# A change to a kernel

A Trainium2 kernel in Tile. Each change is traced through the code before it is run; then its result is given, and at the end why.

## The inputs

From the reference program:

~~~python
D_MODEL = 1024
BATCH = 1
SEQ = 1024
DEPTH = 1
DEC_BATCH = 8
DEC_SEQ = 8
PAST_LEN = 4096
PAGE_SIZE = 128
POOL_WINDOWS = (2, 4, 8, 16)
N_POOL_GROUPS = len(POOL_WINDOWS)
POOL_WIDTH = D_MODEL // 2
POOL_GROUP_DIM = POOL_WIDTH // N_POOL_GROUPS
POOL_STATE = max(POOL_WINDOWS) - 1
ATTN_PATTERNS = ((128, 1), (512, 4), (2048, 16))
N_ATTN_GROUPS = len(ATTN_PATTERNS)
HEAD_DIM = 64
HEADS_PER_GROUP = 4
N_HEADS = N_ATTN_GROUPS * HEADS_PER_GROUP
QKV_WIDTH = N_HEADS * HEAD_DIM
ATTN_OUT_WIDTH = HEADS_PER_GROUP * HEAD_DIM
GATE_WIDTH = D_MODEL
IN_SPLITS = (POOL_WIDTH, POOL_WIDTH + QKV_WIDTH, POOL_WIDTH + 2 * QKV_WIDTH,
             POOL_WIDTH + 3 * QKV_WIDTH, POOL_WIDTH + 3 * QKV_WIDTH + GATE_WIDTH)
IN_WIDTH = POOL_WIDTH + 3 * QKV_WIDTH + 2 * GATE_WIDTH
D_FF = 4 * D_MODEL
QBLOCK = 128
EPS = 1e-6
F32 = jnp.float32
kernel_name = 'gated_pool_dilated_attn_decoder_step'
_drawn_inputs = setup_inputs
def setup_inputs(seed: int = 0) -> dict:
    key = jax.random.key(seed)
    ks = jax.random.split(key, 20)
    nrm = lambda k, shape, sc: jax.random.normal(k, shape, F32) * sc
    return {
        'x_prompt': nrm(ks[0], (BATCH, SEQ, D_MODEL), 1.0),
        'x_sample': nrm(ks[1], (DEC_BATCH, DEC_SEQ, D_MODEL), 1.0),
        'state_pool': nrm(ks[2], (DEPTH, DEC_BATCH, POOL_STATE, POOL_WIDTH), 1.0),
        'cache_kv1': nrm(ks[3], (DEPTH, DEC_BATCH, min(ATTN_PATTERNS[0][0], PAST_LEN), 2, HEADS_PER_GROUP, HEAD_DIM), 1.0),
        'cache_kv2': nrm(ks[4], (DEPTH, DEC_BATCH, min(ATTN_PATTERNS[1][0], PAST_LEN), 2, HEADS_PER_GROUP, HEAD_DIM), 1.0),
        'cache_kv3': nrm(ks[5], (DEPTH, DEC_BATCH, min(ATTN_PATTERNS[2][0], PAST_LEN), 2, HEADS_PER_GROUP, HEAD_DIM), 1.0),
        'ln1': 1.0 + nrm(ks[6], (DEPTH, D_MODEL), 0.02),
        'w_in': nrm(ks[7], (DEPTH, D_MODEL, IN_WIDTH), D_MODEL ** -0.5),
        'q_norm': 1.0 + nrm(ks[8], (DEPTH, N_HEADS, HEAD_DIM), 0.02),
        'k_norm': 1.0 + nrm(ks[9], (DEPTH, N_HEADS, HEAD_DIM), 0.02),
        'pool_lin': nrm(ks[10], (DEPTH, N_POOL_GROUPS, POOL_GROUP_DIM, POOL_GROUP_DIM), POOL_GROUP_DIM ** -0.5),
        'pool_scale': 1.0 + nrm(ks[11], (DEPTH, POOL_WIDTH), 0.02),
        'w_pa': nrm(ks[12], (DEPTH, POOL_WIDTH, D_MODEL), POOL_WIDTH ** -0.5),
        'w_pb': nrm(ks[13], (DEPTH, ATTN_OUT_WIDTH, D_MODEL), ATTN_OUT_WIDTH ** -0.5),
        'w_o': nrm(ks[14], (DEPTH, D_MODEL, D_MODEL), D_MODEL ** -0.5),
        'ln2': 1.0 + nrm(ks[15], (DEPTH, D_MODEL), 0.02),
        'w_up': nrm(ks[16], (DEPTH, D_MODEL, D_FF), D_MODEL ** -0.5),
        'w_down': nrm(ks[17], (DEPTH, D_FF, D_MODEL), D_FF ** -0.5),
    }
def setup_inputs(seed=0):
    import zlib
    import numpy as np
    out = dict(_drawn_inputs(seed))
    spreads = {}
    factors = {'ln1': 2.726, 'q_norm': 8.0, 'k_norm': 3.852, 'pool_scale': 5.874, 'ln2': 9.881}
    for name, (base, spread) in spreads.items():
        noise = np.random.default_rng([zlib.crc32(name.encode()), seed]).standard_normal(out[name].shape)
        drawn = base * np.exp(spread * noise) if base else spread * noise
        out[name] = __import__('jax').numpy.asarray(drawn.astype(out[name].dtype))
    for name, factor in factors.items():
        out[name] = (out[name] * factor).astype(out[name].dtype)
    return out
~~~

## The kernel

This version passes the check below. Parts that the changes do not touch are left out, as marked.

~~~python
from contextlib import ExitStack
import concourse.bass as bass
import concourse.tile as tile
from concourse import mybir
from concourse._compat import with_exitstack
F32 = mybir.dt.float32
F32R = mybir.dt.float32r
AF = mybir.ActivationFunctionType
ALU = mybir.AluOpType
AX = mybir.AxisListType
PSUM = bass.MemoryType.PSUM
DRAM = bass.MemoryType.DRAM
P = 128
D = 1024
SEQ = 1024
NB, NT = 8, 8
TOK = SEQ + NB * NT
KD = D // P
CH = 384
# ... lines 20 to 23 left out
DIL = (1, 4, 16)
HD = 64
KPC = 4
LOWP = -1500
@with_exitstack
def decoder_step(ctx, tc, i, o):
    nc = tc.nc
    v_, s_, g_, t_ = nc.vector, nc.scalar, nc.gpsimd, nc.tensor
    dma = nc.sync.dma_start
# ... lines 33 to 38 stand in the diff
    off = [0]
    def take(n):
# ... lines 41 to 47 stand in the diff
    wqs = cp.tile([P, 6], F32, name="wqs")
    xms = cp.tile([P, 9], F32, name="xms")
# ... lines 50 to 55 left out
    wp = pool("w")
    throttle = []
    def split(dst_hi, dst_lo, src):
        ins = s_.activation(dst_hi, src, AF.Copy)
        v_.tensor_tensor(dst_lo, src, dst_hi.bitcast(F32), op=ALU.subtract)
# ... lines 61 to 69 stand in the diff
            ins = split(wt[:, 0, a:a + 512], wt[:, 1, a:a + 512], raw)
        throttle.append(ins)
        return wt
    def by_k(wt, kb=KD):
# ... lines 74 to 85 left out
    amix_d = [dp.tile([P, 4, 2, CH], F32, name=f"amix_d{c}") for c in range(3)]
    attn_d = [dp.tile([P, 2, 2, CH], F32, name=f"attn_d{c}") for c in range(3)]
    mix_d = [[dp.tile([P, 2, 6 - 4 * j, CH], F32, name=f"mix_d{c}_{j}") for j in range(2)] for c in range(3)]
    rb_d = dp.tile([P, TOK], F32, name="rb_d")
# ... lines 90 to 103 stand in the diff
        return rb
    dma(cols, i["cols"])
    ctx.enter_context(tc.manual_schedule(engines={mybir.EngineType.PE}))
    pb, pb2, psm, psm2 = ExitStack(), ExitStack(), ExitStack(), ExitStack()
    pa, px = ExitStack(), ExitStack()
    sp1 = psm.enter_context(tc.tile_pool(name="smp1", bufs=1, side="right", reuse_waits="tile"))
    xp = pa.enter_context(tc.tile_pool(name="pooling", bufs=1, side="right", reuse_waits="tile"))
    xq = px.enter_context(tc.tile_pool(name="xp", bufs=1, reuse_waits="tile"))
    ps = px.enter_context(tc.tile_pool(name="ps_a", bufs=1, space=PSUM))
    rb_s = xp.tile([P, TOK], F32, name="rb_s")
# ... lines 114 to 120 stand in the diff
    def split_x(c, k):
        c0, n = CHUNKS[c]
        hi, lo = (act[s][k][:, c0:c0 + n] for s in range(2))
        s_.activation(hi, xs[c, k], AF.Copy, scale=ln1[:, k:k + 1])
        v_.scalar_tensor_tensor(lo, xs[c, k], ln1[:, k:k + 1], hi.bitcast(F32), op0=ALU.mult, op1=ALU.subtract)
    def first(j):
# ... lines 127 to 129 left out
    L = 15 + SEQ
    LS = L + NB * 23
    exts = {}
    def pool_input(ja, wt, c, hooks=(None, None)):
# ... lines 134 to 140 left out
    def pool_evac(ja, c, pts):
        c0, n = CHUNKS[c]
        for m in range(2):
            ext = exts[2 * ja + m]
            npr = min(n, SEQ - c0)
            s_.copy(ext[:, 15 + c0:15 + c0 + npr], pts[m][:, :npr])
            if npr < n:
# ... lines 148 to 154 stand in the diff
    dma(cst, i["consts"])
    lin = xp.tile([P, 4, P], F32, name="lin")
    dma(lin, i["lin"])
    v_.tensor_scalar(wqs, wqc, HD ** -0.5, None, op0=ALU.mult)
    open_ext(0)
# ... lines 160 to 166 stand in the diff
                t_.matmul(rt[b][:w], xs[c, k][:, b * P:b * P + w], ones[:, :1], start=(k == 0), stop=(k == KD - 1))
# ... lines 168 to 173 left out
    def x_scale(c):
        c0, n = CHUNKS[c]
        rb = bcast(rtok[:, 3 * c:3 * c + 3], n, xq, ps, f"x{c}")
# ... lines 177 to 202 left out
    def pooling(g):
        ext = exts[g]
        smp = ext[:, L:].rearrange("p (b t) -> p b t", b=NB)
        v_.tensor_tensor(ext[:, 15:L], ext[:, 15:L], rb_s[:, :SEQ], op=ALU.mult)
        v_.tensor_tensor(smp[:, :, 15:], smp[:, :, 15:], rb_s[:, SEQ:].rearrange("p (t b) -> p b t", b=NB), op=ALU.mult)
        dma_st(o["pool_prompt"][g], ext[:, SEQ:SEQ + 15])
# ... lines 209 to 220 stand in the diff
        v_.scalar_tensor_tensor(smp[:, :, 15:], cur[:, L:].rearrange("p (b t) -> p b t", b=NB)[:, :, 15:], 1.0 / w,
                                smp[:, :, 15:], op0=ALU.mult, op1=ALU.subtract)
        return a, smp[:, :, 15:].rearrange("p b t -> p t b")
    def pool_branch():
        for g in range(4):
            dp_, ds_ = pooling(g)
# ... lines 227 to 238 stand in the diff
                dma_st(amix_d[c][:, g, :, :n], st[:, :, :n].bitcast(F32))
    ap1 = pb.enter_context(tc.tile_pool(name="att1", bufs=1, reuse_waits="tile"))
    ps = pb.enter_context(tc.tile_pool(name="ps_b", bufs=1, space=PSUM, reuse_waits="tile"))
    osm = sp1.tile([P, 3, 4, 66], F32, name="osm")
    active, waiting, cool = [], [], [0]
    done = set()
    def start(gen, tag, now=False):
        def run():
            yield from gen
            done.add(tag)
        if now:
            r = run()
            next(r)
            active.append(r)
        else:
            waiting.append(run())
    def step():
        for r in list(active):
            if next(r, True):
                active.remove(r)
        cool[0] -= 1
        if waiting and cool[0] <= 0:
            r = waiting.pop(0)
            if not next(r, True):
                active.append(r)
            cool[0] = 2
# ... lines 265 to 284 stand in the diff
                    hs = slice(h * HD, (h + 1) * HD)
                    if j == 0:
# ... lines 287 to 311 stand in the diff
                    rows = slice(e * HD, (e + 1) * HD)
# ... lines 313 to 354 stand in the diff
        v_.tensor_tensor(w, e, den, op=ALU.mult)
        v_.tensor_reduce(mm, w.rearrange("p g h -> p h g"), axis=AX.X, op=ALU.add)
        v_.reciprocal(mm, mm)
        v_.tensor_tensor(e, e, mm.unsqueeze(1).to_broadcast([P, 3, 4]), op=ALU.mult)
        return e
    def weigh(oc, e):
        for g in range(3):
            v_.tensor_tensor(oc[g], oc[g], e[:, g, :].unsqueeze(2).to_broadcast([P, 4, HD]), op=ALU.mult)
# ... lines 363 to 369 stand in the diff
    def split_ps(hi, lo, src):
# ... lines 371 to 378 stand in the diff
            dma(lv, src[:, 512:])
        else:
            for q in range(2):
                src = qkv_d[2][q].rearrange("(n r) c -> r n c", r=8)[r]
# ... lines 383 to 385 left out
    def strided_attention(g, r, h=0):
# ... lines 387 to 390 left out
        keys = []
        for j, (ld, lv) in enumerate(blocks):
            own = j == len(blocks) - 1
# ... lines 394 to 401 stand in the diff
            dst = o_d[2].rearrange("(n r) c -> r n c", r=8)[r]
        dma_st(dst, oc)
    prev0 = {}
    def local_attention(b, qkv, vt):
        name = f"g0b{b}"
# ... lines 407 to 436 stand in the diff
                        ap=[[512, NT * NB], [DIL[2] * NB * 512, KPC], [1, 256]])
            dma(t[64 * hf:64 * hf + 64], a)
# ... lines 439 to 452 stand in the diff
        nm = osm[:, g, :, 64]
        v_.tensor_reduce(nm, sc.rearrange("p i h -> p h i"), axis=AX.X, op=ALU.max, negate=True)
        v_.tensor_tensor(sc, sc, nm.unsqueeze(1).to_broadcast([P, 65, 4]), op=ALU.add)
        s_.activation(sc, sc, AF.Exp)
        v_.tensor_reduce(osm[:, g, :, 65], sc.rearrange("p i h -> p h i"), axis=AX.X, op=ALU.add)
        acc = osm[:, g, :, :64]
# ... lines 459 to 469 left out
    def sample_shared_keys(g, qkv):
        R = DIL[g]
        U = NT // R
        mask = (ms0, ms1)[g]
# ... lines 474 to 492 stand in the diff
                    dst = qS[rows, :, h // 2, :].rearrange("p b (u r h) -> p b u r h", u=U, r=R)[:, :, :, r, h]
# ... lines 494 to 518 stand in the diff
                v_.memset(pT, 0.0)
# ... lines 520 to 552 stand in the diff
                s_.activation(e, e, AF.Exp)
                v_.tensor_tensor(w, e, den, op=ALU.mult)
                v_.tensor_reduce(mm, w.rearrange("p g h -> p h g"), axis=AX.X, op=ALU.add)
                yield
        v_.reciprocal(mm, mm)
        v_.tensor_tensor(e, e, mm.unsqueeze(1).to_broadcast([P, 3, 4]), op=ALU.mult)
        weigh([osm[:, g, :, :64] for g in range(3)], e)
# ... lines 560 to 566 stand in the diff
    for g in range(2):
# ... lines 568 to 579 left out
    for g in (2, 1, 0):
        if g == 1:
            assert "p" in done
# ... lines 583 to 592 stand in the diff
        dma_st(o[f"kv{g + 1}_sample"][W - NT:].rearrange("t b c -> (t b) c"), qkv[:64, 256:])
        dma_st(new_d[g].rearrange("t b c -> (t b) c"), qkv[:64])
        if g == 2:
# ... lines 596 to 602 stand in the diff
        if g == 1:
# ... lines 604 to 608 left out
        for b in range(8):
            t0 = b * P
            name = f"{g}_{b}"
            qkv, vt = qkv_block(g, wts, b, name, False)
            if SEQ - t0 <= WIN[g]:
# ... lines 614 to 617 left out
                else:
                    dma_st(dst[:, :256], qkv[:, 256:512])
                    dma_st(dst[:, 256:], vt)
            if g > 0:
                dma_st(qkv_d[g][b // 4][t0 % 512:t0 % 512 + P], qkv)
            else:
                start(local_attention(b, qkv, vt), (0, b), now=True)
            if g == 1 and b == 3:
                for r in range(4):
                    start(strided_attention(1, r, 0), (1, r, 0))
            for _ in range(3 if g == 2 else 1):
                own_step(1)
            if g == 0 and b == 4:
                while (2, "own") not in done:
                    own_step(1)
                start(sample_finish(), "s", now=True)
                assert {(0, "s"), (1, "s")} <= done
    while "s" not in done:
        step()
    psm2.close()
    psm.close()
    pc = ExitStack()
    gp = pc.enter_context(tc.tile_pool(name="gates", bufs=1, side="right", reuse_waits="tile"))
    rb_g = gp.tile([P, TOK], F32, name="rb_g")
    dma(rb_g, rb_d)
    units = [(c, m) for c in range(3) for m in range(2)]
    def gate(x, d, c, m, wt, bufs):
# ... lines 645 to 651 stand in the diff
        return t
    for d in range(4):
        wga = by_k(panel(i["w_in"][11 + d], f"ga{d}"))
        sga = [gate("a", d, c, m, wga, 6) for c, m in units]
        if d == 0:
            while active or waiting:
# ... lines 658 to 660 left out
            abp = pc.enter_context(tc.tile_pool(name="ab", bufs=1, reuse_waits="tile"))
            psc = pc.enter_context(tc.tile_pool(name="ps_c", bufs=1, space=PSUM, reuse_waits="tile"))
# ... lines 663 to 668 left out
        for u, (c, m) in enumerate(units):
            n = CHUNKS[c][1]
# ... lines 671 to 684 stand in the diff
    yp = pool("y", reuse_waits="tile")
# ... lines 686 to 688 left out
    hp = pd.enter_context(tc.tile_pool(name="h", bufs=1, side="right", reuse_waits="tile"))
    ps = pd.enter_context(tc.tile_pool(name="ps_d", bufs=1, space=PSUM, reuse_waits="tile"))
# ... lines 691 to 694 left out
    sqa = [hp.tile([P, n], F32, name=f"sqa{c}") for c, (c0, n) in enumerate(CHUNKS)]
    hms = hp.tile([P, 9], F32, name="hms")
# ... lines 697 to 703 stand in the diff
        for b, w in ((slice(0, n // P), P), (slice(n // P, 3), n % P)):
# ... lines 705 to 708 left out
    def norm_scale(c):
        c0, n = CHUNKS[c]
        rb = bcast(hr[:, 3 * c:3 * c + 3], n, hp, ps, f"h{c}")
        s_.copy(rbh[:, c0:c0 + n], rb[:, :n])
    todo = []
# ... lines 714 to 720 stand in the diff
                po = acc_tile(f"ph{kk}_{c}")
                gemm(po[:, :n], KD, lambda s, k: wt[:, s, k, m * P:(m + 1) * P], lambda s, k: act[s][k][:, c0:c0 + n])
                v_.tensor_tensor(y[kk][:, c0:c0 + n], po[:, :n], xr[:, m, :n], op=ALU.add)
# ... lines 724 to 730 stand in the diff
                    todo.pop(0)()
# ... lines 732 to 739 left out
    fp = None
    for f in range(NG):
        wt = by_k(panel(i["w_up"][f], f"u{f}"))
        zz = []
        for c, (c0, n) in enumerate(CHUNKS):
# ... lines 745 to 751 left out
            if fp is None:
# ... lines 753 to 763 stand in the diff
                v_.tensor_tensor(z[:, m, 1, :n], q[:, :n], z[:, m, 0, :n].bitcast(F32), op=ALU.subtract)
# ... lines 765 to 771 stand in the diff
                if f == NG - 1:
                    dma_st(o["yT"][k * P:(k + 1) * P, c0:c0 + n], yc)
    shifts = []
    for g, rows in ((2, 60), (1, 63), (0, 60)):
        src, dst = i[f"cache_kv{g + 1}"], o[f"kv{g + 1}_sample"]
# ... lines 777 to 784 left out
def _constants(np):
    q, k = np.arange(128)[:, None], np.arange(128)[None, :]
    z = lambda ok: np.where(ok, 0.0, NEG)
    parts = [
# ... lines 789 to 795 stand in the diff
    ]
    t, h, j = (q // 4) % 8, q % 4, np.arange(136)[None, :]
    for r in (1, 4):
        new = j - 128
        ok = np.where(j < 128, j * r + t % r >= t, (new <= t) & ((t - new) % r == 0))
        parts.append(z(ok))
    parts += [
        (np.arange(4)[None, :] == h) * 1.0,
    ]
    return np.ascontiguousarray(np.concatenate(parts, axis=1).astype(np.float32))
_OUTS = {
    "yT": (1024, 1088), "pool_prompt": (4, 128, 15), "pool_sample": (4, 128, 8, 15),
# ... lines 808 to 862 left out
    for name, shape in _OUTS.items():
# ... lines 864 to 868 left out
~~~

## The check

Each version is built for the chip and then run in the instruction-level simulator with its race detector on. The run must end, and the outputs must be finite and agree with the reference within bounds. A version can fail by a data race, a semaphore race, a deadlock, NaN or inf, wrong values, a read of memory that it has not written, or a refusal by the build. The simulator fills memory that was never written with NaN and refuses most reads of bytes that still belong to an earlier tile. Tile gives a tile its slot at its first write; tiles of one tag take their slots in the order in which the code first writes them, while other ready work may be reordered; a deadlock over slots is found when the kernel is built. The race detector takes semaphore waits and drains, with what follows from them, as order. Queue order serves between TensorE's matmuls and transposes, except in the row-tile case below; on another engine it does not order a compute instruction's write after an earlier compute instruction's read, whatever the distance. It also counts as data races, when nothing orders them, two engines on one PSUM bank and 32-partition quadrant, reads included; two matmuls from different row tiles of one tiling mode into one bank and quadrant; and two Pool instructions in which different Q7 cores both read or both write the same 16 partitions, the cores being counted from each operand's start partition. A wait on an engine's compute instruction covers its earlier compute instructions. Most reads of SBUF or PSUM bytes last written under another tensor's name are refused, padding included.

## Change 1, to the kernel above

~~~diff
--- before.py
+++ after.py
@@ -33,6 +33,10 @@
     dma_st = nc.sync.dma_start
     def pool(name, bufs=1, **kw):
         return ctx.enter_context(tc.tile_pool(name=name, bufs=bufs, **kw))
+    turn = {}
+    def rr(p, shape, dt, name, tag, bufs):
+        n = turn[p, tag] = turn.get((p, tag), -1) + 1
+        return p.tile(shape, dt, name=name, tag=f"{tag}.{n % bufs}", bufs=1)
     cp = pool("const")
     cst = cp.tile([P, i["consts"].shape[1]], F32, name="cst")
     cols = cp.tile([P, i["cols"].shape[1]], F32, name="cols")
@@ -41,7 +45,7 @@
         r = cst[:, off[0]:off[0] + n]
         off[0] += n
         return r
-    ident, m1, m3, swap, halves, hmask, icnt, ms0, ms1, hsel = (take(n) for n in (128, 256, 128, 128, 64, 1, 15, 136, 136, 4))
+    ident, m1, m3, halves, hmask, icnt, ms0, ms1, hsel = (take(n) for n in (128, 256, 128, 64, 1, 15, 136, 136, 4))
     ln1, ln2, pscale, wqc = cols[:, 0:8], cols[:, 8:16], cols[:, 16:20], cols[:, 20:26]
     ones = cp.tile([P, P], F32, name="ones")
     mhalf = cp.tile([P, 8], F32, name="mhalf")
@@ -61,9 +65,9 @@
         return ins
     def panel(src, name, between=None):
         n = src.shape[1]
-        wt = wp.tile([P, 2, 2048], F32R, name=f"w_{name}", tag="w", bufs=3)
+        wt = rr(wp, [P, 2, 2048], F32R, name=f"w_{name}", tag="w", bufs=3)
         for a in range(0, n, 512):
-            raw = wp.tile([P, 512], F32, name=f"raw_{name}_{a}", tag="raw", bufs=4)
+            raw = rr(wp, [P, 512], F32, name=f"raw_{name}_{a}", tag="raw", bufs=4)
             dma(raw, src[:, a:a + 512])
             if between is not None:
                 between(a // 512)
@@ -90,14 +94,17 @@
     new_d = [dp.tile([NT, NB, 768], F32, name=f"new_d{g}") for g in range(3)]
     so_d = [dp.tile([NT, NB, 4, 66], F32, name=f"so_d{g}") for g in range(2)]
     acc_p = pool("acc", space=PSUM)
-    def acc_tile(name):
-        return acc_p.tile([P, 512], F32, name=name, tag="acc", bufs=4)
+    BANK = {"q": 0, "k": 1, "v": 2, "m": 3}
+    def bank(kind, name):
+        return acc_p.tile([P, 512], F32, name=name, tag=f"acc.{BANK[kind]}", bufs=1)
+    def acc_tile(name, tag="acc", bufs=4):
+        return rr(acc_p, [P, 512], F32, name, tag, bufs)
     def bcast(r, n, pool_sb, pool_ps, tag):
-        dg = pool_sb.tile([P, 3, P], F32, name=f"dg_{tag}", tag="dg", bufs=1)
+        dg = pool_sb.tile([P, 3, P], F32, name=f"dg_{tag}", tag="dg")
         for b in range(3):
             m = min(P, n - b * P)
             v_.tensor_scalar(dg[:m, b, :m], ident[:m, :m], r[:m, b:b + 1], None, op0=ALU.mult)
-        rb = pool_ps.tile([P, CH], F32, name=f"rb_{tag}", tag="rb", bufs=1)
+        rb = pool_ps.tile([P, CH], F32, name=f"rb_{tag}", tag="rb")
         for b in range(3):
             m = min(P, n - b * P)
             t_.matmul(rb[:, b * P:b * P + m], ones[:m], dg[:m, b, :m], start=True, stop=True)
@@ -114,7 +121,7 @@
     xs = {}
     def load_x(c, j):
         c0, n = CHUNKS[c]
-        x = xq.tile([P, 2, CH], F32, name=f"xs{c}_{j}", tag="xs", bufs=8)
+        x = rr(xq, [P, 2, CH], F32, name=f"xs{c}_{j}", tag="xs", bufs=8)
         dma(x[:, :, :n], i["xT"][:, 2 * j:2 * j + 2, c0:c0 + n])
         for k in range(2):
             xs[c, 2 * j + k] = x[:, k, :n]
@@ -148,7 +155,7 @@
                 s_.copy(ext[:, L:].rearrange("p (b t) -> p b t", b=NB)[:, :, 15:],
                         pts[m][:, npr:n].rearrange("p (t b) -> p b t", b=NB))
     def open_ext(g):
-        exts[g] = xp.tile([P, LS], F32, name=f"ext{g}", tag="ext", bufs=4)
+        exts[g] = rr(xp, [P, LS], F32, name=f"ext{g}", tag="ext", bufs=4)
         v_.memset(exts[g][:, :15], 0.0)
         dma(exts[g][:, L:].rearrange("p (b t) -> p b t", b=NB)[:, :, :15], i["stateT"][g])
     wt = by_k(panel(i["w_in"][0], "a0", first))
@@ -160,7 +167,7 @@
     open_ext(1)
     def x_sums(c):
         n = CHUNKS[c][1]
-        rt = [ps.tile([P, 1], F32, name=f"rt{c}_{b}", tag="rt", bufs=3) for b in range(3)]
+        rt = [rr(ps, [P, 1], F32, name=f"rt{c}_{b}", tag="rt", bufs=3) for b in range(3)]
         for k in range(KD):
             for b in range(3):
                 w = min(P, n - b * P)
@@ -209,12 +216,12 @@
         dma_st(o["pool_sample"][g], smp[:, :, 8:])
         cur, w = ext, 1
         for st in range(g + 1):
-            nxt = xp.tile([P, LS], F32, name=f"win{g}_{st}", tag="win", bufs=2)
+            nxt = rr(xp, [P, LS], F32, name=f"win{g}_{st}", tag="win", bufs=2)
             lo = 2 * w - 1
             v_.tensor_tensor(nxt[:, lo:], cur[:, lo:], cur[:, lo - w:LS - w], op=ALU.add)
             cur, w = nxt, 2 * w
         a, ssum = ext[:, 15:L], cur[:, 15:L]
-        fx = xp.tile([P, 15], F32, name=f"fx{g}", tag="fx", bufs=1)
+        fx = xp.tile([P, 15], F32, name=f"fx{g}", tag="fx")
         v_.tensor_tensor(fx[:, :w - 1], ssum[:, :w - 1], icnt[:, :w - 1], op=ALU.mult)
         v_.tensor_tensor(a[:, :w - 1], fx[:, :w - 1], a[:, :w - 1], op=ALU.subtract)
         v_.scalar_tensor_tensor(a[:, w - 1:], ssum[:, w - 1:], 1.0 / w, a[:, w - 1:], op0=ALU.mult, op1=ALU.subtract)
@@ -227,12 +234,12 @@
             yield
             for c, (c0, n) in enumerate(CHUNKS):
                 yield
-                pl = acc_tile(f"pl{g}_{c}")
+                pl = bank("m", f"pl{g}_{c}")
                 npr = min(n, SEQ - c0)
                 t_.matmul(pl[:, :npr], lin[:, g, :], dp_[:, c0:c0 + npr], start=True, stop=True)
                 if npr < n:
                     t_.matmul(pl[:, npr:n].rearrange("p (t b) -> p t b", b=NB), lin[:, g, :], ds_, start=True, stop=True)
-                st = sp1.tile([P, 2, CH], F32R, name=f"am{g}_{c}", tag="pc", bufs=2)
+                st = rr(sp1, [P, 2, CH], F32R, name=f"am{g}_{c}", tag="pc", bufs=2)
                 s_.activation(st[:, 0, :n], pl[:, :n], AF.Copy, scale=pscale[:, g:g + 1])
                 v_.scalar_tensor_tensor(st[:, 1, :n], pl[:, :n], pscale[:, g:g + 1], st[:, 0, :n].bitcast(F32),
                                         op0=ALU.mult, op1=ALU.subtract)
@@ -265,20 +272,20 @@
     def qkv_block(g, wts, blk, name, sample):
         n = NB * NT if sample else P
         cols_ = slice(blk * P, blk * P + n)
-        qkv = ap1.tile([P, 768], F32, name=f"qkv{name}", tag="qkv", bufs=2)
+        qkv = rr(ap1, [P, 768], F32, name=f"qkv{name}", tag="qkv", bufs=2)
         vt = qkv[:n, 512:]
         if g == 0 and not sample:
-            vt = ap.tile([P, 256], F32, name=f"v{name}", tag="ldv", bufs=6)
-        sq = ap1.tile([P, HD], F32, name=f"sq{name}", tag="sq", bufs=2)
+            vt = rr(ap, [P, 256], F32, name=f"v{name}", tag="v0", bufs=3)
         for j in range(3):
-            pt = acc_tile(f"p{'qkv'[j]}{name}")
+            pt = bank("qkv"[j], f"p{'qkv'[j]}{name}")
             wt = by_k(wts[j])
             gemm(pt[:n, :256], KD, lambda s, k: act[s][k][:, cols_], lambda s, k: wt[:, s, k, :])
             if j < 2:
-                ms = ap1.tile([P, 4], F32, name=f"ms{name}_{j}", tag="ms", bufs=4)
-                r = ap1.tile([P, 4], F32, name=f"mr{name}_{j}", tag="mr", bufs=4)
+                ms = rr(ap1, [P, 4], F32, name=f"ms{name}_{j}", tag="ms", bufs=4)
+                r = rr(ap1, [P, 4], F32, name=f"mr{name}_{j}", tag="mr", bufs=4)
                 for h in range(4):
-                    s_.activation(sq[:n], pt[:n, h * HD:(h + 1) * HD], AF.Square, accum_out=ms[:n, h:h + 1])
+                    s_.activation(qkv[:n, j * 256 + h * HD:j * 256 + (h + 1) * HD], pt[:n, h * HD:(h + 1) * HD], AF.Square,
+                                  accum_out=ms[:n, h:h + 1])
                 v_.tensor_scalar(ms[:n], ms[:n], 1.0 / HD, xeps[:n, blk:blk + 1], op0=ALU.mult, op1=ALU.add)
                 g_.tensor_tensor(r[:n], ms[:n], mhalf[:n, :4], op=ALU.pow)
                 for h in range(4):
@@ -287,25 +294,26 @@
                         s_.activation(qkv[:n, hs], pt[:n, hs], AF.Copy, scale=r[:n, h:h + 1])
                     else:
                         v_.scalar_tensor_tensor(qkv[:n, 256 + h * HD:256 + (h + 1) * HD], pt[:n, hs], r[:n, h:h + 1],
-                                                wrow[:n, 1, hs], op0=ALU.mult, op1=ALU.mult)
+                                                wrow[:n, hs], op0=ALU.mult, op1=ALU.mult)
             else:
                 s_.activation(vt, pt[:n, :256], AF.Copy, scale=rtok[:n, blk:blk + 1])
             step()
         return qkv, vt
-    def transposed(g, src, name, k_only=False, n=P):
-        tp = ps.tile([P, 4, P], F32, name=f"tq{name}", tag="t", bufs=2)
+    def transposed(g, src, name, k_only=False, n=P, tag="qkT"):
+        tp = rr(ps, [P, 4, P], F32, name=f"tq{name}", tag="t", bufs=2)
         for j in range(2 if k_only else 0, 4):
             t_.transpose(tp[:, j, :n], src[:n, j * P:(j + 1) * P], ident[:n, :n])
-        qkT = ap.tile([P, 4, P], F32, name=f"qkT{name}", tag="qkT", bufs=4)
+        qkT = rr(ap, [P, 4, P], F32, name=f"qkT{name}", tag=tag, bufs=2)
         for j in range(0 if k_only else 2):
             s_.activation(qkT[:, j, :n], tp[:, j, :n], AF.Copy, scale=wqs[:, 2 * g + j:2 * g + j + 1])
         v_.tensor_copy(qkT[:, 2:, :n], tp[:, 2:, :n])
         return qkT
-    def attention(g, keys, qT, out, name):
+    def attention(g, keys, qT, name, local):
+        st = rr(ap, [P, 8], F32, name=f"st{name}", tag="st", bufs=6)
         nk = len(keys)
         mask = m3 if g == 2 else (m1 if nk == 2 else m1[:, P:])
         W = nk * P
-        sc = [ps.tile([P, 2, 256], F32, name=f"s{name}_{e}", tag="s", bufs=2) for e in range(2)]
+        sc = [rr(ps, [P, 2, 256], F32, name=f"s{name}_{e}", tag="s", bufs=2) for e in range(2)]
         for hp in range(2):
             for j, (kT, _) in enumerate(keys):
                 for e in range(2):
@@ -313,42 +321,44 @@
                     t_.matmul(sc[e][:, hp, j * P:(j + 1) * P], qT[rows, hp, :], kT[rows, 2 + hp, :], start=True, stop=True)
         sms = []
         for e in range(2):
-            sm = ap.tile([P, 2, 256], F32, name=f"sm{name}_{e}", tag="sm", bufs=3)
+            sm = rr(ap, [P, 2, 256], F32, name=f"sm{name}_{e}", tag="sm", bufs=3)
             sms.append(sm)
             v_.tensor_tensor(sm[:, :, :W], sc[e][:, :, :W], mask.unsqueeze(1).to_broadcast([P, 2, W]), op=ALU.add)
-            v_.tensor_reduce(out[:, 256 + e:260:2], sm[:, :, :W], axis=AX.X, op=ALU.max, negate=True)
+            v_.tensor_reduce(st[:, e:4:2], sm[:, :, :W], axis=AX.X, op=ALU.max, negate=True)
             for hp in range(2):
                 h = 2 * hp + e
-                s_.activation(sm[:, hp, :W], sm[:, hp, :W], AF.Exp, bias=out[:, 256 + h:257 + h],
-                              accum_out=out[:, 260 + h:261 + h])
+                s_.activation(sm[:, hp, :W], sm[:, hp, :W], AF.Exp, bias=st[:, h:h + 1],
+                              accum_out=st[:, 4 + h:5 + h])
         yield
         yield
         pTs = []
         for e in range(2):
-            tp = ps.tile([P, 4, P], F32, name=f"tp{name}_{e}", tag="t", bufs=2)
+            tp = rr(ps, [P, 4, P], F32, name=f"tp{name}_{e}", tag="t", bufs=2)
             for hp in range(2):
                 for j in range(nk):
                     t_.transpose(tp[:, hp * nk + j, :], sms[e][:, hp, j * P:(j + 1) * P], ident)
-            pT = ap.tile([P, 4, P], F32, name=f"pT{name}_{e}", tag="pT", bufs=3)
+            pT = rr(ap, [P, 4, P], F32, name=f"pT{name}_{e}", tag="pT", bufs=3)
             pTs.append(pT)
             s_.copy(pT[:, :2 * nk, :], tp[:, :2 * nk, :])
-            if e == 0:
-                yield
+            yield
+        po = bank("m", f"po{name}")[:, :256]
         for e in range(2):
-            if e == 0:
-                po = acc_tile(f"po{name}")[:, :256]
             for hp in range(2):
                 h = 2 * hp + e
                 for j, (_, vr) in enumerate(keys):
                     t_.matmul(po[:, h * HD:(h + 1) * HD], pTs[e][:, hp * nk + j, :], vr[:, h * HD:(h + 1) * HD],
                               start=(j == 0), stop=(j == nk - 1))
-            if e == 0:
-                yield
+        if local:
+            out = rr(ap, [P, 264], F32, name=f"oc{name}", tag="oc0", bufs=2)
+        else:
+            out = rr(ap, [P, 264], F32, name=f"oc{name}", tag="oc", bufs=2)
         s_.copy(out[:, :256], po)
+        v_.tensor_copy(out[:, 256:], st)
+        return out
     def weights(nm, den, name):
-        mm = ap.tile([P, 4], F32, name=f"cm{name}", tag="cm", bufs=2)
-        e = ap.tile([P, 3, 4], F32, name=f"ce{name}", tag="ce", bufs=2)
-        w = ap.tile([P, 3, 4], F32, name=f"cw{name}", tag="cw", bufs=2)
+        mm = rr(ap, [P, 4], F32, name=f"cm{name}", tag="cm", bufs=2)
+        e = rr(ap, [P, 3, 4], F32, name=f"ce{name}", tag="ce", bufs=2)
+        w = rr(ap, [P, 3, 4], F32, name=f"cw{name}", tag="cw", bufs=2)
         v_.tensor_reduce(mm, nm.rearrange("p g h -> p h g"), axis=AX.X, op=ALU.min)
         v_.tensor_tensor(e, mm.unsqueeze(1).to_broadcast([P, 3, 4]), nm, op=ALU.subtract)
         s_.activation(e, e, AF.Exp)
@@ -363,7 +373,7 @@
         v_.tensor_tensor(oc[0], oc[0], oc[1], op=ALU.add)
         v_.tensor_tensor(oc[0], oc[0], oc[2], op=ALU.add)
     def store_attn(tp, n, t0, name):
-        st = ap.tile([P, 2, 2, P], F32R, name=f"at{name}", tag="at", bufs=1)
+        st = ap.tile([P, 2, 2, P], F32R, name=f"at{name}", tag="at")
         split_ps(st[:, :, 0, :n], st[:, :, 1, :n], tp)
         c = t0 // CH
         dma_st(attn_d[c][:, :, :, t0 - c * CH:t0 - c * CH + n], st[:, :, :, :n].bitcast(F32))
@@ -371,8 +381,8 @@
         s_.activation(hi, src, AF.Copy)
         v_.tensor_tensor(lo, src, hi.bitcast(F32), op=ALU.subtract)
     def load_block(g, r, h, name):
-        ld = ap.tile([P, 512], F32, name=f"ld{name}", tag="ld", bufs=2)
-        lv = ap.tile([P, 256], F32, name=f"lv{name}", tag="ldv", bufs=6)
+        ld = rr(ap, [P, 512], F32, name=f"ld{name}", tag="ld", bufs=2)
+        lv = rr(ap, [P, 256], F32, name=f"lv{name}", tag="ldv", bufs=4)
         if g == 1:
             src = qkv_d[1][h].rearrange("(l r) c -> r l c", r=4)[r]
             dma(ld, src[:, :512])
@@ -394,8 +404,7 @@
             qkT = transposed(g, ld, name if own else name + "p", not own)
             keys.append((qkT, lv))
         yield
-        oc = ap.tile([P, 264], F32, name=f"oc{name}", tag="oc", bufs=3)
-        yield from attention(g, keys, qkT, oc, name)
+        oc = yield from attention(g, keys, qkT, name, False)
         if g == 1:
             dst = o_d[1][h].rearrange("(l r) c -> r l c", r=4)[r]
         else:
@@ -407,30 +416,29 @@
         t0 = b * P
         yield
         yield
-        qkT = transposed(0, qkv, name)
+        qkT = transposed(0, qkv, name, tag="qkT0")
         prev0[b] = (qkT, vt)
         yield
-        oc = [ap.tile([P, 264], F32, name=f"oc{name}", tag="oc", bufs=3)]
-        yield from attention(0, ([prev0[b - 1]] if b else []) + [prev0[b]], qkT, oc[0], name)
+        oc = yield from attention(0, ([prev0[b - 1]] if b else []) + [prev0[b]], qkT, name, True)
         while not {(2, r, 0) for r in range(8)} | {(1, r, b // 4) for r in range(4)} <= done:
             yield
-        ol = ap.tile([P, 2, 264], F32, name=f"ol{name}", tag="ol", bufs=1)
+        ol = ap.tile([P, 2, 264], F32, name=f"ol{name}", tag="ol")
         dma(ol[:, 0, :], o_d[1][b // 4][t0 % 512:t0 % 512 + P])
         dma(ol[:, 1, :], o_d[2][t0:t0 + P])
-        md = ap.tile([P, 3, 8], F32, name=f"md{name}", tag="md", bufs=2)
-        v_.tensor_copy(md[:, 0, :], oc[0][:, 256:])
+        md = rr(ap, [P, 3, 8], F32, name=f"md{name}", tag="md", bufs=2)
+        v_.tensor_copy(md[:, 0, :], oc[:, 256:])
         v_.tensor_copy(md[:, 1:, :], ol[:, :, 256:])
         e = weights(md[:, :, :4], md[:, :, 4:], name)
-        o3 = [x[:, :256].rearrange("p (h d) -> p h d", h=4) for x in (oc[0], ol[:, 0, :], ol[:, 1, :])]
+        o3 = [x[:, :256].rearrange("p (h d) -> p h d", h=4) for x in (oc, ol[:, 0, :], ol[:, 1, :])]
         weigh(o3, e)
         yield
         yield
-        tp = ps.tile([P, 4, P], F32, name=f"tc{name}", tag="t", bufs=2)
+        tp = rr(ps, [P, 4, P], F32, name=f"tc{name}", tag="t", bufs=2)
         for j in range(2):
-            t_.transpose(tp[:, j, :], oc[0][:, j * P:(j + 1) * P], ident)
+            t_.transpose(tp[:, j, :], oc[:, j * P:(j + 1) * P], ident)
         store_attn(tp[:, :2, :], P, t0, name)
     def piece(kv, j, name):
-        t = sp1.tile([P, KPC, 256], F32, name=f"pc{name}", tag="pc", bufs=2)
+        t = rr(sp1, [P, KPC, 256], F32, name=f"pc{name}", tag="pc", bufs=2)
         src = i["cache_kv3"]
         for hf in range(2):
             a = bass.AP(tensor=src.tensor, offset=src.offset + (64 * hf + j) * DIL[2] * NB * 512 + kv * 256,
@@ -439,14 +447,14 @@
         return t
     def sample_own_keys(qs):
         g = 2
-        sc = sp1.tile([P, 65, 4], F32, name="sc", tag="sc", bufs=1)
+        sc = sp1.tile([P, 65, 4], F32, name="sc", tag="sc")
         for j in range(0, 64, KPC):
             t = piece(0, j, f"k{j}")
             v_.tensor_tensor(t, t, qs[:, :256].unsqueeze(1).to_broadcast([P, KPC, 256]), op=ALU.mult)
             v_.tensor_reduce(sc[:, j:j + KPC, :].rearrange("p i h -> p (i h)"),
                              t.rearrange("p i (h d) -> p (i h) d", h=4), axis=AX.X, op=ALU.add)
             yield
-        st = sp1.tile([P, 256], F32, name="ss", tag="ss", bufs=1)
+        st = sp1.tile([P, 256], F32, name="ss", tag="ss")
         v_.tensor_tensor(st, qs[:, :256], qs[:, 256:512], op=ALU.mult)
         v_.tensor_reduce(sc[:, 64, :], st.rearrange("p (h d) -> p h d", h=4), axis=AX.X, op=ALU.add)
         v_.tensor_scalar(sc[:, 64, :], sc[:, 64, :], hmask, None, op0=ALU.add)
@@ -474,19 +482,20 @@
         yield
         yield
         qkT = transposed(g, qkv, f"s{g}", n=64)
-        qkn = sp.tile([P, 4, 64], F32, name=f"qkn{g}", tag="qkn", bufs=1)
+        qkn = sp.tile([P, 4, 64], F32, name=f"qkn{g}", tag="qkn")
         v_.tensor_copy(qkn, qkT[:, :, :64])
         for bg in range(2):
             name = f"s{g}{bg}"
             bs = slice(4 * bg, 4 * bg + 4)
-            s = acc_tile(f"ps{name}")
+            p = sp.tile([P, 136], F32, name=f"p{name}", tag="sp")
+            ob = rr(sp, [P, 66], F32, name=f"ob{name}", tag="ob", bufs=2)
             for r in range(R):
-                kt = sp.tile([P, 2, 4, 136], F32, name=f"kt{name}_{r}", tag="kt", bufs=2)
+                kt = rr(sp, [P, 2, 4, 136], F32, name=f"kt{name}_{r}", tag="kt", bufs=2)
                 for pr in range(2):
                     dma(kt[:, pr, :, :128], i[f"kT{g + 1}"][r, :, pr, bs, :])
                 v_.tensor_copy(kt[:, :, :, 128:],
                                qkn[:, 2:, :].rearrange("p j (t b) -> p j b t", b=NB)[:, :, bs, :])
-                qS = sp.tile([P, 4, 2, 32], F32, name=f"qS{name}_{r}", tag="qS", bufs=2)
+                qS = rr(sp, [P, 4, 2, 32], F32, name=f"qS{name}_{r}", tag="qS", bufs=2)
                 v_.memset(qS, 0.0)
                 for h in range(4):
                     rows = slice((h % 2) * HD, (h % 2 + 1) * HD)
@@ -494,25 +503,25 @@
                     src = qkn[rows, h // 2, :].rearrange("p (u r b) -> p b u r", u=U, r=R)[:, bs, :, r]
                     v_.tensor_copy(dst, src)
                 yield
+                yield
+                s = bank("m", f"ps{name}_{r}")
                 for pr in range(2):
                     for b in range(4):
                         t_.matmul(s[32 * b:32 * b + 32, :136], qS[:, b, pr, :], kt[:, pr, b, :],
-                                  start=(r == 0 and pr == 0), stop=(r == R - 1 and pr == 1))
-            p = sp.tile([P, 136], F32, name=f"p{name}", tag="sp", bufs=1)
-            ob = sp.tile([P, 66], F32, name=f"ob{name}", tag="ob", bufs=2)
-            v_.tensor_tensor(p, s[:, :136], mask, op=ALU.add)
+                                  start=(pr == 0), stop=(pr == 1))
+                v_.tensor_tensor(p, s[:, :136], p if r else mask, op=ALU.add)
             v_.tensor_reduce(ob[:, 64:65], p, axis=AX.X, op=ALU.max, negate=True)
             s_.activation(p, p, AF.Exp, bias=ob[:, 64:65], accum_out=ob[:, 65:66])
-            vn = sp.tile([NT, 4, 256], F32, name=f"vn{name}", tag="kt", bufs=2)
+            vn = rr(sp, [NT, 4, 256], F32, name=f"vn{name}", tag="kt", bufs=2)
             dma(vn, new_d[g][:, bs, 512:])
             yield
             yield
-            tp = ps.tile([P, 4, P], F32, name=f"tp{name}", tag="t", bufs=2)
+            tp = rr(ps, [P, 4, P], F32, name=f"tp{name}", tag="t", bufs=2)
             t_.transpose(tp[:, 0, :], p[:, :128], ident)
             t_.transpose(tp[:NT, 1, :], p[:, 128:], ident)
-            pn = sp.tile([NT, P], F32, name=f"pn{name}", tag="pn", bufs=1)
+            pn = sp.tile([NT, P], F32, name=f"pn{name}", tag="pn")
             v_.tensor_copy(pn, tp[:NT, 1, :])
-            pT = sp.tile([P, 4, R, 32], F32, name=f"pT{name}", tag="spT", bufs=1)
+            pT = sp.tile([P, 4, R, 32], F32, name=f"pT{name}", tag="spT")
             if R == 1:
                 v_.tensor_copy(pT.rearrange("p b r c -> p (b r c)"), tp[:, 0, :])
             else:
@@ -520,33 +529,39 @@
                 for r in range(R):
                     view = lambda a: a.rearrange("p b (u r h) -> p b u r h", u=U, r=R)[:, :, :, r, :]
                     v_.tensor_copy(view(pT[:, :, r, :]), view(tp[:, 0, :].rearrange("p (b c) -> p b c", b=4)))
-            yield
-            po = acc_tile(f"po{name}")[:, :256]
-            for b in range(4):
-                t_.matmul(po[32 * b:32 * b + 32, :], pn[:, 32 * b:32 * b + 32], vn[:, b, :], start=True, stop=False)
+            od = sp.tile([P, 4, HD], F32, name=f"od{name}", tag="od")
+            of = od.rearrange("p h d -> p (h d)")
             for r in range(R):
-                vt = sp.tile([P, 4, 256], F32, name=f"vt{name}_{r}", tag="kt", bufs=2)
+                vt = rr(sp, [P, 4, 256], F32, name=f"vt{name}_{r}", tag="kt", bufs=2)
                 dma(vt, i[f"cache_kv{g + 1}"].rearrange("(m r) b c -> r m b c", r=R)[r][:, bs, 256:])
                 yield
+                yield
+                po = bank("m", f"po{name}_{r}")[:, :256]
                 for b in range(4):
-                    t_.matmul(po[32 * b:32 * b + 32, :], pT[:, b, r, :], vt[:, b, :], start=False, stop=(r == R - 1))
-            od = sp.tile([P, 4, HD], F32, name=f"od{name}", tag="od", bufs=1)
-            v_.tensor_tensor(od, po.rearrange("p (h d) -> p h d", h=4), hsel.unsqueeze(2).to_broadcast([P, 4, HD]), op=ALU.mult)
+                    t_.matmul(po[32 * b:32 * b + 32, :], pT[:, b, r, :], vt[:, b, :], start=True, stop=(r > 0))
+                if r == 0:
+                    for b in range(4):
+                        t_.matmul(po[32 * b:32 * b + 32, :], pn[:, 32 * b:32 * b + 32], vn[:, b, :], start=False, stop=True)
+                    s_.copy(of, po)
+                else:
+                    v_.tensor_tensor(of, of, po, op=ALU.add)
+            v_.tensor_tensor(od, od, hsel.unsqueeze(2).to_broadcast([P, 4, HD]), op=ALU.mult)
             v_.tensor_reduce(ob[:, :64], od.rearrange("p h d -> p d h"), axis=AX.X, op=ALU.add)
             for b in range(4):
                 dma_st(so_d[g][:, 4 * bg + b], ob[32 * b:32 * b + 32])
         dma(osm[:64, g], so_d[g].rearrange("t b h c -> (t b) h c"))
     def sample_finish():
         nm, den = osm[:, :, :, 64], osm[:, :, :, 65]
-        mm = ap.tile([P, 4], F32, name="sfm", tag="cm", bufs=2)
-        e = ap.tile([P, 3, 4], F32, name="sfe", tag="ce", bufs=2)
-        w = ap.tile([P, 3, 4], F32, name="sfw", tag="cw", bufs=2)
-        res = sp.tile([P, 256], F32, name="sres", tag="od", bufs=1)
+        mm = rr(ap, [P, 4], F32, name="sfm", tag="cm", bufs=2)
+        e = rr(ap, [P, 3, 4], F32, name="sfe", tag="ce", bufs=2)
+        w = rr(ap, [P, 3, 4], F32, name="sfw", tag="cw", bufs=2)
+        res = sp.tile([P, 256], F32, name="sres", tag="od")
         v_.tensor_reduce(mm, nm.rearrange("p g h -> p h g"), axis=AX.X, op=ALU.min)
         for op in (ALU.min, ALU.add):
             yield
-            pw = ps.tile([P, 4, P], F32, name=f"sfp{int(op == ALU.add)}", tag="t", bufs=2)
-            t_.matmul(pw[:, 0, :4], swap, mm, start=True, stop=True)
+            pw = rr(ps, [P, 4, P], F32, name=f"sfp{int(op == ALU.add)}", tag="t", bufs=2)
+            for a in (0, 64):
+                t_.matmul(pw[a:a + 64, 0, :4], ident[:, 64 - a:128 - a], mm, start=True, stop=True)
             v_.tensor_tensor(mm, mm, pw[:, 0, :4], op=op)
             if op == ALU.min:
                 v_.tensor_tensor(e, mm.unsqueeze(1).to_broadcast([P, 3, 4]), nm, op=ALU.subtract)
@@ -560,7 +575,7 @@
         v_.tensor_copy(res.rearrange("p (h d) -> p h d", h=4), osm[:, 0, :, :64])
         yield
         yield
-        pt = ps.tile([P, 4, P], F32, name="sft", tag="t", bufs=2)
+        pt = rr(ps, [P, 4, P], F32, name="sft", tag="t", bufs=2)
         for j in range(2):
             t_.matmul(pt[:, j, :64], res[:, j * P:(j + 1) * P], halves, start=True, stop=True)
         store_attn(pt[:, :2, :64], 64, SEQ, "s")
@@ -583,10 +598,9 @@
             pa.close()
             ap = pb2.enter_context(tc.tile_pool(name="att2", bufs=1, reuse_waits="tile"))
             sp = psm2.enter_context(tc.tile_pool(name="smp2", bufs=1, side="right", reuse_waits="tile"))
-        wrow = ap1.tile([P, 2, 256], F32, name=f"wrow{g}", tag="wrow", bufs=1)
+        wrow = ap1.tile([P, 256], F32, name=f"wrow{g}", tag="wrow")
         nq = i["qk_norm"]
-        dma(wrow, bass.AP(tensor=nq.tensor, offset=nq.offset + g * 512, ap=[[0, P], [256, 2], [1, 256]]))
-        v_.tensor_scalar(wrow[:, 0, :], wrow[:, 0, :], HD ** -0.5, None, op0=ALU.mult)
+        dma(wrow, bass.AP(tensor=nq.tensor, offset=nq.offset + g * 512 + 256, ap=[[0, P], [1, 256]]))
         wts = [panel(i["w_in"][2 + 3 * j + g], f"qkv{g}_{j}") for j in range(3)]
         qkv, _ = qkv_block(g, wts, 8, f"s{g}", True)
         W = WIN[g]
@@ -596,7 +610,9 @@
             qs = sp1.tile([P, 768], F32, name="qs")
             for hf in range(2):
                 dma(qs[64 * hf:64 * hf + 64], new_d[g].rearrange("t b c -> (t b) c"))
-            v_.tensor_tensor(qs[:, :256], qs[:, :256], wrow[:, 0, :], op=ALU.mult)
+            wq = sp1.tile([P, 256], F32, name="wq", tag="ss")
+            dma(wq, bass.AP(tensor=nq.tensor, offset=nq.offset + g * 512, ap=[[0, P], [1, 256]]))
+            v_.scalar_tensor_tensor(qs[:, :256], wq, HD ** -0.5, qs[:, :256], op0=ALU.mult, op1=ALU.mult)
             own_keys = sample_own_keys(qs)
         else:
             start(sample_shared_keys(g, qkv), (g, "s"), now=True)
@@ -645,7 +661,7 @@
         c0, n = CHUNKS[c]
         pg = acc_tile(f"pg{x}{d}_{c}_{m}")
         gemm(pg[:, :n], KD, lambda s, k: wt[:, s, k, m * P:(m + 1) * P], lambda s, k: act[s][k][:, c0:c0 + n], step)
-        t = gp.tile([P, CH], F32, name=f"sg{x}{d}_{c}_{m}", tag=f"sg{x}", bufs=bufs)
+        t = rr(gp, [P, CH], F32, name=f"sg{x}{d}_{c}_{m}", tag=f"sg{x}", bufs=bufs)
         v_.tensor_tensor(t[:, :n], pg[:, :n], rb_g[:, c0:c0 + n], op=ALU.mult)
         s_.activation(t[:, :n], t[:, :n], AF.Sigmoid)
         step()
@@ -671,14 +687,14 @@
             ms = slice(m * P, (m + 1) * P)
             name = f"{d}_{c}_{m}"
             ga, gb = sga[u], gate("b", d, c, m, wgb, 2)
-            pa_ = psc.tile([P, CH], F32, name=f"pa{name}", tag="pa", bufs=2)
+            pa_ = rr(psc, [P, CH], F32, name=f"pa{name}", tag="pa", bufs=2)
             gemm(pa_[:, :n], 4, lambda s, k: wab[:, s, k, ms], lambda s, k: ab[c][:, k, s, :n])
-            pb_ = psc.tile([P, CH], F32, name=f"pb{name}", tag="pb", bufs=2)
+            pb_ = rr(psc, [P, CH], F32, name=f"pb{name}", tag="pb", bufs=2)
             gemm(pb_[:, :n], 2, lambda s, k: wab[:, s, 4 + k, ms], lambda s, k: ab[c][:, 4 + k, s, :n])
             v_.tensor_tensor(ga[:, :n], pa_[:, :n], ga[:, :n], op=ALU.mult)
             v_.tensor_tensor(gb[:, :n], pb_[:, :n], gb[:, :n], op=ALU.mult)
             v_.tensor_tensor(ga[:, :n], ga[:, :n], gb[:, :n], op=ALU.add)
-            st = gp.tile([P, 2, CH], F32R, name=f"mx{name}", tag="mx", bufs=2)
+            st = rr(gp, [P, 2, CH], F32R, name=f"mx{name}", tag="mx", bufs=2)
             split(st[:, 0, :n], st[:, 1, :n], ga[:, :n])
             dma_st(mix_d[c][d // 3][:, :, 2 * (d % 3) + m, :n], st[:, :, :n].bitcast(F32))
     pc.close()
@@ -697,7 +713,7 @@
     hr = hp.tile([P, 9], F32, name="hr")
     def norm_sums(c):
         n = CHUNKS[c][1]
-        rt = ps.tile([P, 3], F32, name=f"rth{c}", tag="rt", bufs=1)
+        rt = ps.tile([P, 3], F32, name=f"rth{c}", tag="rt")
         for b in range(3):
             w = min(P, n - b * P)
             t_.matmul(rt[:w, b:b + 1], sqa[c][:, b * P:b * P + w], ones[:, :1], start=True, stop=True)
@@ -714,7 +730,7 @@
     for d in range(4):
         wt = by_k(panel(i["w_o"][d], f"o{d}"))
         for c, (c0, n) in enumerate(CHUNKS):
-            xr = hp.tile([P, 2, CH], F32, name=f"xr{d}_{c}", tag="xr", bufs=2)
+            xr = rr(hp, [P, 2, CH], F32, name=f"xr{d}_{c}", tag="xr", bufs=2)
             dma(xr[:, :, :n], i["xT"][:, 2 * d:2 * d + 2, c0:c0 + n])
             for m in range(2):
                 kk = 2 * d + m
@@ -724,7 +740,7 @@
                 if kk == 0:
                     s_.activation(sqa[c], y[kk][:, c0:c0 + n], AF.Square)
                 else:
-                    sq = hp.tile([P, CH], F32, name=f"hq{kk}_{c}", tag="hq", bufs=2)
+                    sq = rr(hp, [P, CH], F32, name=f"hq{kk}_{c}", tag="hq", bufs=2)
                     s_.activation(sq[:, :n], y[kk][:, c0:c0 + n], AF.Square)
                     v_.tensor_tensor(sqa[c], sqa[c], sq[:, :n], op=ALU.add)
                 if todo:
@@ -753,11 +769,11 @@
                 pd.close()
                 fp = ctx.enter_context(tc.tile_pool(name="ffn", bufs=1, side="right", reuse_waits="tile"))
                 ps = ctx.enter_context(tc.tile_pool(name="ps_e", bufs=1, space=PSUM, reuse_waits="tile"))
-            z = fp.tile([P, 2, 2, CH], F32R, name=f"z{f}_{c}", tag="z", bufs=4)
+            z = rr(fp, [P, 2, 2, CH], F32R, name=f"z{f}_{c}", tag="z", bufs=4)
             zz.append(z)
             for m in range(2):
-                r = fp.tile([P, CH], F32, name=f"r{f}_{c}_{m}", tag="r", bufs=2)
-                q = fp.tile([P, CH], F32, name=f"q{f}_{c}_{m}", tag="q", bufs=2)
+                r = rr(fp, [P, CH], F32, name=f"r{f}_{c}_{m}", tag="r", bufs=2)
+                q = rr(fp, [P, CH], F32, name=f"q{f}_{c}_{m}", tag="q", bufs=2)
                 v_.scalar_tensor_tensor(r[:, :n], pzs[m][:, :n], 0.0, rbh[:, c0:c0 + n], op0=ALU.max, op1=ALU.mult)
                 s_.activation(z[:, m, 0, :n], r[:, :n], AF.Square)
                 v_.tensor_tensor(q[:, :n], r[:, :n], r[:, :n], op=ALU.mult)
@@ -765,7 +781,7 @@
         wt = by_k(panel(i["w_down"][f], f"d{f}"), 2)
         for c, (c0, n) in enumerate(CHUNKS):
             for k in range(KD):
-                py = ps.tile([P, CH], F32, name=f"py{f}_{c}_{k}", tag="py", bufs=4)
+                py = rr(ps, [P, CH], F32, name=f"py{f}_{c}_{k}", tag="py", bufs=4)
                 gemm(py[:, :n], 2, lambda s, m: wt[:, s, m, k * P:(k + 1) * P], lambda s, m: zz[c][:, m, s, :n])
                 yc = y[k][:, c0:c0 + n]
                 v_.tensor_tensor(yc, yc, py[:, :n], op=ALU.add)
@@ -789,7 +805,6 @@
         np.eye(128),
         z(k >= q), z(k <= q),
         z((k <= q) & ((q - k) % 2 == 0)),
-        (q == (k + 64) % 128) * 1.0,
         (q % 64 == k[:, :64]) * 1.0,
         z(q < 64),
         np.broadcast_to(1.0 / np.arange(1, 16), (128, 15)),
~~~

### Trace

1. Hunks in order.
- `rr` turns a tag with `bufs` slots into tags `tag.0`, `tag.1` and so on, each one slot deep, chosen by a counter per pool and tag.
- `swap` leaves the constants.
- `panel` takes tags `w` and `raw` through `rr`.
- `bank(kind)` fixes acc tags 0 to 3. `acc_tile` rotates over the same four tags. `bcast`, `load_x`, `open_ext`, `x_sums`, `win` and `fx` change their slot form only.
- `pool_branch` uses bank m, and its stage is `pc`.
- `qkv_block` uses banks q, k, v and tag `v0` with 3 slots. The squares go into `qkv` and `sq` is gone.
- `transposed` takes a tag. `attention` gets a `st` tile, one more yield, and allocates `oc` or `oc0` itself.
- `local_attention` and `load_block` get separate tags.
- `sample_shared_keys` gets one score bank per `r`, `p` as an SBUF accumulator, doubled yields per `r`, and `po` summed in `od`.
- `sample_finish` replaces `swap` by two matmuls on `ident`.
- `wrow` is halved and `wq` shares tag `ss`.
- Gates, psc, hp and ffn use `rr` only, and `_constants` drops one part.

2. Constants. `take` and `parts` both lose a 128-column entry between m3 and halves, so the later offsets agree. Swap by `ident`: for a=0 the stationary operand is columns 64..127, so output row i takes mm[64+i]. For a=64 it is columns 0..63, so row 64+i takes mm[i]. That is the old swap, and the two outputs lie in different quadrants.

3. `wrow` and `wq`. `offset + g * 512 + 256` is the k row that `wrow[:, 1, :]` held. `wq` is the q row, and `(wq * HD ** -0.5) * qs` matches the two removed operations up to rounding. `wq` is written by its DMA and last read before `own_keys` is created, so tile `ss` follows it in the one slot.

4. Squares in `qkv`. For j=0 each 64-column piece is written by Square and then overwritten by the scaled copy. For j=1 the overwrite is on VectorE. These are tracked writes to one tile, and the consumers read after the second. The values are unchanged.

5. Attention statistics. `st[:, e:4:2]` holds heads e and e+2, `st[:, 4 + h:5 + h]` the sums, and `v_.tensor_copy(out[:, 256:], st)` restores the old layout. Both parts of `out` are written before the DMA or `weigh` reads it.

6. Could bank m be held across a yield? `pl`, `po`, and the sample `s` and `po` are each allocated, filled and evacuated with no yield between. One slot therefore cannot be caught between generators.

7. Sample arithmetic. The first `r` adds the mask and later ones add `p`, so `p` is the same sum. In `po`, every b starts on its own quadrant with `start=True`. For r=0 the `pn` matmul then adds with `start=False`, and VectorE adds the later banks to `of`. That is sound: the Trainium skill's PSUM page has a first matmul clear only its bank and the written quadrants.

8. Local tiles. Block b's `vt` is last read by local b+1, about 13 steps after 3b. `vt` of b+3 is traced before that, at 3b+11. Does the late release form a cycle? That write is on ScalarE, and no PE work before the earlier `po` needs the new `vt`. PE can advance and free the slot, so there is none.

9. Yields of `sample_shared_keys` for g=1, R=4. The old count was 2 at the start and per bg 4 + 2 + 1 + 4 = 11, together 24. `start(..., now=True)` consumes yield 1, and 24 further steps end it. The g=1 loop makes exactly 8 blocks × 3 `step()` = 24, so it ended before g=0's generator began. The new count is 2, then per bg 8 + 2 + 8 = 18, together 38.

10. Where does g=1 stand when g=0 starts? The printed steps are 24, plus 3 from `qkv_block(0, ..., True)`, giving 27, so g=1 stands at yield 28. At that point bg=1 has all four `kt` and `qS` written, and the score matmul of r=3 is pending. The two generators now overlap. The bodies of `own_step` and the five lines after `if g == 1:` are left out, so extra steps there cannot be counted.

11. `kt` turns. g=1, bg=0 takes 4 `kt`, 1 `vn` and 4 `vt`: numbers 0..8. In bg=1 the `kt` tiles are 9..12.
- Step 28: g=1 passes to yield 29 and takes `vn`, number 13, tag `kt.1`. g=0 goes to yield 2.
- Step 29: g=1 goes to yield 30. g=0 runs `transposed` and takes `kt`, number 14, tag `kt.0`.
- Step 30: g=1 runs its transposes and takes `vt` for r=0, number 15, tag `kt.1`.

Without the overlap `vt` would be number 14, in the other slot from `vn`.

12. Follow slot `kt.1`. `dma(vt, ...)` is the first write of number 15 and needs `vn`, number 13, released. The only read of `vn` is `t_.matmul(..., pn..., vn[:, b, :], start=False, stop=True)`. It stands after the four matmuls that read `vt[:, b, :]` in the same r=0 body. PE is under `manual_schedule`, so the `vn` matmul cannot pass the `vt` matmul. The `vt` matmul waits for the DMA, the DMA for the slot, and the slot for the `vn` matmul, which is a cycle. The old order read `vn` before `vt` was even allocated, so it had no such cycle.

13. Is there a second one? `pT` has tag `spT` with one slot. g=0 writes its `pT` on the way to yield 7, when g=1 is at yield 34. g=1 still has r=1, 2, 3 matmuls reading its own `pT`, the last after yield 38. g=0's `po` matmul comes when g=1 reaches yield 36, before those on PE. g=0's `pT` waits for PE work queued behind its own reader, so this is also a cycle. `qkn` and `p` of g=1 are finished in time.

14. The assert at b == 4: g=1 needs 38 steps and gets 27 + 15 = 42. g=0 has 14 yields and gets 15 steps. Both are done, so the assert does not fire first.

15. Weighing. The values, constants and local tiles hold. The doubled yields make (1, "s") outlive the start of (0, "s"), and shared one-deep slots then cross the fixed PE order. Both cycles are independent of timing, and the build should find them. What could avert them is about eleven further `step()` calls in the left-out lines. The forecast is a deadlock over slots.

Verdict before the run: it deadlocks (chance of passing: 30 in 100).

### Result

The version deadlocked.

~~~text
DeadlockException: Deadlock detected!
Tile lvg1r2h1p_4330 (needed by I-4332, InstDMACopy from kernel.py::389) is waiting for a slot of tag 'ldv.0' of pool 'att2' (bufs=1); all of that tag's slots are held by lvg1r0h1p_4034.
Tile vts11_0_4144 (needed by I-4145, InstDMACopy from kernel.py::536) is waiting for a slot of tag 'kt.1' of pool 'smp2' (bufs=1); all of that tag's slots are held by vns11_4017.
Tile lvg1r2h1_4334 (needed by I-4336, InstDMACopy from kernel.py::389) is waiting for a slot of tag 'ldv.1' of pool 'att2' (bufs=1); all of that tag's slots are held by lvg1r0h1_4038.
Tile lvg1r3h1p_4487 (needed by I-4489, InstDMACopy from kernel.py::389) is waiting for a slot of tag 'ldv.2' of pool 'att2' (bufs=1); all of that tag's slots are held by lvg1r1h1p_4170.
Tile w_ga0_5804 (needed by I-5807, InstActivation from kernel.py::63) is waiting for a slot of tag 'w.2' of pool 'w' (bufs=1); all of that tag's slots are held by w_qkv0_0_3742.
Tile ldg1r2h1p_4329 (needed by I-4331, InstDMACopy from kernel.py::388) is waiting for a slot of tag 'ld.0' of pool 'att2' (bufs=1); all of that tag's slots are held by ldg1r1h1p_4169.
Tile ldg1r2h1_4333 (needed by I-4335, InstDMACopy from kernel.py::388) is waiting for a slot of tag 'ld.1' of pool 'att2' (bufs=1); all of that tag's slots are held by ldg1r1h1_4173.
Tile lvg1r3h1_4491 (needed by I-4493, InstDMACopy from kernel.py::389) is waiting for a slot of tag 'ldv.3' of pool 'att2' (bufs=1); all of that tag's slots are held by lvg1r1h1_4174.
Tile olg0b1_5033 (needed by I-5034, InstDMACopy from kernel.py::426) is waiting for a slot of tag 'ol' of pool 'att2' (bufs=1); all of that tag's slots are held by olg0b0_4769.
Tile vts00_0_4371 (needed by I-4372, InstDMACopy from kernel.py::536) is waiting for a slot of tag 'kt.0' of pool 'smp2' (bufs=1); all of that tag's slots are held by vns00_4234.
[cut]
~~~

## Trying a fix

Step 12 found it: vts11_0_4144 waits in kt.1 for vns11_4017, whose matmul PE issues later. The doubled per-r yields cause the overlap. Single ones give g=1 22 yields against 24 steps. Likewise, pT reads after a yield and the gates' rotating acc bank across step() are mended.

~~~diff
--- before.py
+++ after.py
@@ -341,5 +341,6 @@
             pTs.append(pT)
             s_.copy(pT[:, :2 * nk, :], tp[:, :2 * nk, :])
-            yield
+            if e == 0:
+                yield
         po = bank("m", f"po{name}")[:, :256]
         for e in range(2):
@@ -504,5 +505,4 @@
                     v_.tensor_copy(dst, src)
                 yield
-                yield
                 s = bank("m", f"ps{name}_{r}")
                 for pr in range(2):
@@ -535,5 +535,4 @@
                 vt = rr(sp, [P, 4, 256], F32, name=f"vt{name}_{r}", tag="kt", bufs=2)
                 dma(vt, i[f"cache_kv{g + 1}"].rearrange("(m r) b c -> r m b c", r=R)[r][:, bs, 256:])
-                yield
                 yield
                 po = bank("m", f"po{name}_{r}")[:, :256]
@@ -660,5 +659,5 @@
     def gate(x, d, c, m, wt, bufs):
         c0, n = CHUNKS[c]
-        pg = acc_tile(f"pg{x}{d}_{c}_{m}")
+        pg = bank("qkv"[(2 * c + m) % 3], f"pg{x}{d}_{c}_{m}")
         gemm(pg[:, :n], KD, lambda s, k: wt[:, s, k, m * P:(m + 1) * P], lambda s, k: act[s][k][:, c0:c0 + n], step)
         t = rr(gp, [P, CH], F32, name=f"sg{x}{d}_{c}_{m}", tag=f"sg{x}", bufs=bufs)
~~~

g=1 ends before g=0 starts, so kt, spT and od no longer cross; g=0 needs 10 yields before the assert. Without the yield before po, r1h1 frees its pT before g0b0's second pT, which would otherwise hold a t slot against r3h1's transposes. Gates leave bank m to attention. No tile is added, so space is unchanged. Left-out lines and faults hidden after the first deadlock are the remaining risk. Chance of passing: 76 in 100.

The patched version passed the check.

The run confirms that the patched version passes; it was not run on a chip. The patch cures the fault by ending g=1 first, and gives up the second yield per `r` and the yield after the second `pT`. The `pT` forecast and the gate hunk rest on guesses at left-out lines; no run tested them alone. The `vn` matmuls still follow those on `vt`, so a new overlap could bring the cycle back.

## Why change 1 failed

A one-slot tag is held until the last access to its tile, here by a reader. If that reader stands behind the waiter's own reader in the fixed PE order, the slot can never come free; the rule comes from `manual_schedule` and the message. Before the change, the `vn` matmuls were issued before `vt` was allocated, and g=1 ended its 24 yields before g=0's generator began, which protected `spT` and `od` too.

On a chip. The build stops while the instructions are being ordered, so no program exists and nothing reaches a chip.

The trace in hindsight. Steps 9 to 12 decided it. Recounted, 24, 38, 27, yield 28 and turns 13, 14, 15 hold, and the message confirms the slot and the overlap that step 10 left open.

Step 6, "One slot therefore cannot be caught between generators", is false. g=0's `s_.copy(of, po)` waits for `od`, held by g=1 until after its r=3 `po`; g=1's r=2 `po` needs that same bank m. This further cycle was missed.

Step 13, "comes when g=1 reaches yield 36, before those on PE", is false for r=1, whose matmul is issued one step earlier; only r=2 and r=3 follow. Its `spT` cycle still stands, not run separately. The patched version has neither, since g=1 ends before g=0 starts.

Step 1 says that `attention` gets one more yield. That is false: it had four and after the change still has four, the last moved ahead of `po`. The patched version has three. The trace's forecast does not rest on it.

To carry over. When yields are added to generators that share one-slot rotating tags, recount the turns where two generators overlap. For each pair of turns landing on one slot, check that the holder's last matmul precedes the waiter's reader in the fixed PE order, and do the same for one-slot tiles that a bank is evacuated into.
